# A change to a kernel

A Trainium2 kernel in raw Bass. Each change is traced through the code before it is run; then its result is given, and at the end why.

## The inputs

From the reference program:

~~~python
D_MODEL = 1024
BATCH = 1
SEQ = 256
DEPTH = 2
CHUNK = 64
N_A_LAYERS = DEPTH // 2
N_B_LAYERS = DEPTH - N_A_LAYERS
GMLP_BLOCK = 128
GMLP_WIDTH = D_MODEL
GMLP_GROUPS = 8
GMLP_GROUP_DIM = GMLP_WIDTH // GMLP_GROUPS
N_HEADS = 16
HEAD_DIM = D_MODEL // N_HEADS
LEFT_CHUNKS = 8
BAND = (LEFT_CHUNKS + 1) * CHUNK
PAD = LEFT_CHUNKS * CHUNK
REL_CLIP = 128
REL_SIZE = 2 * REL_CLIP + 1
D_FF = ((8 * D_MODEL // 3 + 127) // 128) * 128
CONV_WIDTH = 3
EPS = 1e-6
NEG_INF = -1e30
PLE_DIM = 256
SB_HEADS = 8
SB_HEAD_DIM = 64
SB_WIDTH = SB_HEADS * SB_HEAD_DIM
RW_HEADS = 8
RW_HEAD_DIM = 64
RW_WIDTH = RW_HEADS * RW_HEAD_DIM
RW_DECAY_LORA = 64
RW_AAA_LORA = 64
RW_GATE_LORA = 160
RW_GN_EPS = 64e-5
RW_IN = 3 * RW_WIDTH + RW_DECAY_LORA + RW_AAA_LORA + RW_GATE_LORA
HYB_IN = 3 * SB_WIDTH + RW_IN
HYB_OUT = SB_WIDTH + RW_WIDTH
MLA_HEADS = 16
MLA_NOPE = 64
MLA_ROPE = 32
MLA_V = 64
MLA_Q_RANK = 384
MLA_KV_RANK = 256
MLA_DOWN = MLA_Q_RANK + MLA_KV_RANK + MLA_ROPE
def setup_inputs(seed=0):
    out = dict(first_inputs(seed))
    for name, value in second_inputs(seed + 1).items():
        if name != "x":
            out[name + "_2"] = value
    return out
def setup_inputs(seed=0):
    import zlib
    import numpy as np
    out = dict(_drawn_inputs(seed))
    spreads = {}
    factors = {'a_v_norm_g': 5.007,
     'a_b_s': 7.592,
     'kv_norm_g': 8.0,
     'b_norm_g': 8.0,
     'f_conv_b': 5.26,
     'ffn_conv_b_2': 8.0,
     'ple_gate_norm_2': 5.866,
     'rw_a0_2': 4.227,
     'rw_k_k_2': 2.999,
     'rw_ln_w_2': 3.168,
     'rw_ln_b_2': 8.0,
     'mla_q_norm_2': 8.0,
     'mla_kv_norm_2': 5.198}
    for name, (base, spread) in spreads.items():
        noise = np.random.default_rng([zlib.crc32(name.encode()), seed]).standard_normal(out[name].shape)
        drawn = base * np.exp(spread * noise) if base else spread * noise
        out[name] = __import__('jax').numpy.asarray(drawn.astype(out[name].dtype))
    for name, factor in factors.items():
        out[name] = (out[name] * factor).astype(out[name].dtype)
    return out
~~~

## The kernel

This version passes the check below. Parts that the changes do not touch are left out, as marked.

~~~python
from contextlib import ExitStack
import numpy as np
import concourse.bass as bass
from concourse import mybir
F32 = mybir.dt.float32
F32R = mybir.dt.float32r
I32 = mybir.dt.int32
ALU = mybir.AluOpType
ACT = mybir.ActivationFunctionType
AX_X = mybir.AxisListType.X
P = 128
T = 256
D = 1024
KD = D // P
# ... lines 15 to 23 left out
HCON = 6 * 128 + 6 * 64
# ... lines 25 to 29 left out
DECAY = -float(np.exp(np.float64(-0.5)))
# ... lines 31 to 52 left out
N_GM, N_FF0, N_AT, N_FF1, N_FIN1, N_HY, N_FF2, N_PL0, N_ML, N_FF3, N_PL1, N_FIN2 = range(12)
EARLY = {N_GM: ("a_norm", 4), N_FF0: ("f_norm0", 2), N_AT: ("kv_norm", 3), N_FF1: ("f_norm1", 2), N_HY: ("at_norm0", 3),
         N_FF2: ("ff_norm0", 2), N_ML: ("at_norm1", 3), N_FF3: ("ff_norm1", 2)}
EARLY_AT = {n: i for i, n in enumerate(EARLY)}
SCALED_AT = {n: sum(c for m, (_, c) in EARLY.items() if m < n) for n in EARLY}
FOLDED = tuple(n for n in range(12) if n not in (N_FIN1, N_FIN2))
ADDED_BY = {n: sum(2 if m in FOLDED else 1 for m in range(n)) for n in range(12)}
# ... lines 60 to 74 left out
        return c - 4
    if c in (C0["hy"] + 9, C0["hy"] + 10):
        return 2 * C0["hy"] + 19 - c
    if C0["ml_d"] <= c < C0["ml_d"] + 3:
        return C0["ml_d"] + (c - C0["ml_d"] + 1) % 3
    if C0["ml_k"] <= c < C0["ml_q"]:
        return c + 3
    if C0["ml_q"] <= c < C0["ml_o"]:
        return c - 3
    return c
# ... lines 85 to 93 stand in the diff
            return ctx.enter_context(nc.semaphore(name))
        def sb(name, shape, dt=F32, where=ctx):
            return where.enter_context(nc.sbuf_tensor(name, shape, dt))
        raw = [sb(f"raw{i}", [P, CHUNK]) for i in range(RING)]
        w_hi = [sb(f"w_hi{i}", [P, CHUNK], F32R) for i in range(RING)]
        w_lo = [sb(f"w_lo{i}", [P, CHUNK], F32R) for i in range(RING)]
        hT = sb("hT", [P, KD, T])
        vec = sb("vec", [P, NV])
        eye_ones = sb("eye_ones", [P, 2 * P])
        rs = sb("rs", [P, T])
# ... lines 104 to 107 left out
        with ExitStack() as ph:
# ... lines 109 to 153 left out
            with ExitStack() as f:
                pl_e = sb("pl_e", [P, KD, T], where=f)
                pl_sq = sb("pl_sq", [P, KD, T], where=f)
# ... lines 157 to 176 left out
        ps = ctx.enter_context(nc.psum_tensor("ps", [P, 8, 512], F32))
        eye, ones = eye_ones[:, 0:P], eye_ones[:, P:2 * P]
        def half(bank, h):
            return ps[:, bank, T * h:T * h + T]
# ... lines 181 to 186 left out
        def rows(tile, k, n, part):
            if isinstance(k, int):
                return tile[:, k:k + n, part, :]
            return tile[:, bass.ds(k, n), part, :]
# ... lines 191 to 232 left out
            sem(n) for n in ("z_made", "log_made", "stick_made", "after_made", "arg_made", "w_made", "w_masked",
                             "sb_mixed", "sb_hi", "sb_lo")]
        (mu_ready, lora_in, w_proj, a_proj, w_arg, w_sig, a_sig, cum_made, decay_made, kk_made, kk_sq, kk_ss, kk_max,
         kk_rn, rk_made, rk_sum, factors, imdt_made, bonus_made) = [sem(n) for n in (
             "mu_ready", "lora_in", "w_proj", "a_proj", "w_arg", "w_sig", "a_sig", "cum_made", "decay_made", "kk_made",
             "kk_sq", "kk_ss", "kk_max", "kk_rn", "rk_made", "rk_sum", "factors", "imdt_made", "bonus_made")]
        mat_done = sem("mat_done")
        mat_act, mat_dve = sem("mat_act"), sem("mat_dve")
        ch_x, ch_xs, ch_u, ch_us, ch_s, ch_st, ch_y = [
            sem(n) for n in ("ch_x", "ch_xs", "ch_u", "ch_us", "ch_s", "ch_st", "ch_y")]
# ... lines 243 to 250 stand in the diff
        up_done, ml_evac, ml_rope, fold_done, kr_copied, k_evac, kv_hi, kv_lo = [
            sem(n) for n in ("up_done", "ml_evac", "ml_rope", "fold_done", "kr_copied", "k_evac", "kv_hi", "kv_lo")]
        stored = sem("stored")
        block = ctx.enter_context(nc.Block())
        def at_least(eng, s, value):
# ... lines 256 to 263 stand in the diff
            i, b = divmod(j - 3, 4)
            return slot[(1, 0, 2)[i]][:, b, :]
        def hy_bank(g):
            return g if g < 4 else g % 2
        def product_bank(i, b):
            return (2 * i + b) % 3 if i < BESIDE else 2 * ((i + 2) % 4) + b
        def early_tile(n):
            return xB if n in (N_FF1, N_HY, N_ML) else xA
        def flat(i):
            return slot[i][:].rearrange("p b t -> p (b t)")
        class Own:
            def __init__(self, eng, s):
                self.eng, self.s, self.n = eng, s, 0
            def mark(self, ins):
                ins.then_inc(self.s, 1)
                self.n += 1
                return self.n
            def wait(self, n=None):
                self.eng.wait_ge(self.s, self.n if n is None else n)
        class Chunk:
            def __init__(self, first, it=None):
                self.first, self.it, self.slot = first, it, first % RING
            def count(self, more):
                return self.first + more if self.it is None else self.it * RING + (self.first + more)
            def landed(self):
                n = 16 * (self.first // RING + 1)
                return n if self.it is None else self.it * 16 + n
            def ahead(self):
                if self.it is None and self.first + AHEAD >= NCH:
                    return None
                return Chunk(self.first + AHEAD, self.it)
# ... lines 295 to 299 left out
        def wait_up(eng, g):
            if g in ends_chunk:
                eng.wait_ge(chunk_used, ends_chunk[g] + 1)
            else:
                eng.wait_ge(up_done, g + 1 - sum(e < g for e in ends_chunk))
# ... lines 305 to 339 left out
        def _(pool):
            def add_squares(n):
                pool.wait_ge(sq_made, 4 * n + 2)
                nc.gpsimd.tensor_tensor(xt[:, 0:2, :], xt[:, 0:2, :], xt[:, 2:4, :], ALU.add).then_inc(sq_added, 1)
                if n in FOLDED:
                    pool.wait_ge(sq_made, 4 * n + 3)
                    pool.wait_ge(sq_added, ADDED_BY[n] + 1)
                    nc.gpsimd.tensor_tensor(xt[:, 0:2, :], xt[:, 0:2, :], xt[:, 4:6, :], ALU.add).then_inc(sq_added, 1)
# ... lines 348 to 353 left out
            add_squares(N_AT)
            pool.wait_ge(h_updated, 8)
            pool.dma_start(at_bias[:], rel).then_inc(bias_landed, 16)
            pool.wait_ge(sq_added, ADDED_BY[N_AT] + 2)
# ... lines 358 to 369 left out
            pool.dma_start(pl_in[:], p_t[0]).then_inc(p_landed, 16)
# ... lines 371 to 377 left out
            pool.dma_start(pl_in[:], p_t[1]).then_inc(p_landed, 16)
# ... lines 379 to 381 left out
        def _(act):
            own = Own(act, act_own)
            def split_hi(c):
                if c is None:
                    return
                act.wait_ge(raw_landed[c.slot], c.landed())
                at_least(act, chunk_used, c.count(1 - RING))
                nc.scalar.activation(w_hi[c.slot][:], raw[c.slot][:], ACT.Copy).then_inc(hi_made, 1)
            def inverse_root(dst, sums, width, made):
                own.mark(nc.scalar.activation(dst, sums, ACT.Ln, bias=col("eps"), scale=1.0 / width))
                own.wait()
                nc.scalar.activation(dst, dst, ACT.Exp, scale=-0.5).then_inc(made, 1)
# ... lines 394 to 413 left out
            def round_unit(o, dst, u):
                lo, hi = UNITS[u]
                act.wait_ge(xt_made, 8 * o + hi)
                nc.scalar.activation(dst[:, lo:hi, 0, :], xt[:, lo:hi, :], ACT.Copy).then_inc(x_hi_made, 1)
            def round_x(o, dst):
                for u in range(len(UNITS)):
                    round_unit(o, dst, u)
# ... lines 421 to 428 left out
            def ffn(f, n):
# ... lines 430 to 482 left out
                if f >= 2:
                    act.wait_ge(p_landed, 16 * (f - 1))
                    nc.scalar.activation(pl_x[:, :, 0, :], pl_in[:], ACT.Copy).then_inc(p_hi, 1)
# ... lines 486 to 530 left out
            own.mark(nc.scalar.activation(gm_x[:], ps[:, 5, 0:2], ACT.Ln, bias=col("eps"), scale=1.0 / D))
            own.wait()
            own.mark(nc.scalar.activation(gm_x[:], gm_x[:], ACT.Exp, scale=-0.5))
# ... lines 534 to 536 left out
            own.wait()
# ... lines 538 to 568 left out
            for b in range(4):
                square(N_AT, b)
            split_hi(Chunk(C0["at_k"]).ahead())
            root_norm(N_AT)
            round_x(OUT_KV, xB)
            early = EARLY[N_AT][1]
            for g in range(1, early):
                split_hi(Chunk(C0["at_k"] + g).ahead())
            def qkv_copy(g):
                act.wait_ge(chunk_used, C0["at_k"] + g + 1)
                two = ps[:, g if g < 4 else g % 2, :].rearrange("p (b t) -> p b t", b=2)
                if g < 4:
                    ins = nc.scalar.activation(at_k[:, 2 * g:2 * g + 2, :], two, ACT.Copy)
                elif g < 8:
                    ins = nc.scalar.activation(at_qT[:, 2 * (g - 4):2 * (g - 4) + 2, :], two, ACT.Copy, scale=0.125)
                else:
                    ins = nc.scalar.activation(at_v[:, :, T * (g - 8):T * (g - 7)], two, ACT.Copy)
                ins.then_inc(qkv_evac, 1)
            for g in range(5):
                if g >= early:
                    split_hi(Chunk(C0["at_k"] + g).ahead())
                else:
                    act.wait_ge(raw_scaled, SCALED_AT[N_AT] + g + 1)
                qkv_copy(g)
                if g == early - 1:
# ... lines 594 to 643 left out
            def log_parts(u):
# ... lines 645 to 648 left out
                own.mark(nc.scalar.activation(buf, z, ACT.Abs))
                own.wait()
                own.mark(nc.scalar.activation(buf, buf, ACT.Exp, scale=-1.0))
                own.wait()
# ... lines 653 to 659 left out
            def decay(dst, i, sign):
                cums = ps[:, 2:6, :].rearrange("p b (t i n) -> p b t i n", t=2, i=2)
                nc.scalar.activation(slot[dst][:].rearrange("p b (t n) -> p b t n", t=2), cums[:, :, :, i, :], ACT.Exp,
# ... lines 663 to 707 left out
            own.mark(nc.scalar.activation(slot[9][:], slot[9][:], ACT.Ln, scale=65536.0))
            own.wait()
# ... lines 710 to 727 left out
            log_parts(1)
            hy_copy(11)
            weights(0)
            split_hi(Chunk(c0 + 11).ahead())
            log_parts(2)
            weights(1)
            hy_copy(12)
            log_parts(3)
            round_sb(0)
            round_sb(1)
# ... lines 738 to 744 stand in the diff
            act.wait_ge(factors, 5)
            copy_product(0, 3)
            weights(2)
            copy_product(1, 5)
            weights(3)
            copy_product(2, 6)
            split_hi(Chunk(c0 + 12).ahead())
            round_sb(2)
# ... lines 753 to 759 stand in the diff
                nc.scalar.activation(slot[12][:, 2 * b:2 * b + 2, :],
                                     ps[:, 4 + b, :].rearrange("p (b t) -> p b t", b=2), ACT.Copy).then_inc(y_made, 1)
            for b in range(2):
                act.wait_ge(yc_made, b + 1)
                nc.scalar.activation(slot[13][:, 2 * b:2 * b + 2, :], slot[12][:, 2 * b:2 * b + 2, :],
                                     ACT.Square).then_inc(y_sq, 1)
            for b in range(2):
                act.wait_ge(y_var, b + 1)
                own.mark(nc.scalar.activation(slot[14][:, 2 * b:2 * b + 2, :],
                                              ps[:, b, :].rearrange("p (b t) -> p b t", b=2), ACT.Ln,
                                              bias=col("gn_eps")))
                own.wait()
# ... lines 772 to 779 left out
            square(N_FF2, 0)
            split_hi(Chunk(co + 2).ahead())
            for b in range(1, 4):
                square(N_FF2, b)
            split_hi(Chunk(co + 3).ahead())
            root_norm(N_FF2)
            round_x(OUT_FF2, xB)
            ffn(2, N_FF2)
            def ple(i):
                n, o = (N_PL0, OUT_PL0) if i == 0 else (N_PL1, OUT_PL1)
# ... lines 790 to 796 stand in the diff
                    else:
# ... lines 798 to 803 stand in the diff
                    c = Chunk(c0 + 1 + g)
                    if g < 3:
                        split_hi(c.ahead())
                    act.wait_ge(chunk_used, c.count(1))
                    if g >= 2:
                        act.wait_ge(h_updated, 4 * (n if i == 0 else n) + g - 1)
                    nc.scalar.activation(pl_sg[g % 2][:], ps[:, GATE_BANK[g], :].rearrange("p (b t) -> p b t", b=2),
                                         ACT.Sigmoid).then_inc(g_on, 1)
                    if g == 3:
                        nc.scalar.preload_act_table_set("natural_log_exp_and_others")
# ... lines 814 to 909 left out
        def _(dve):
            own = Own(dve, dve_own)
            def link(ins):
                own.mark(ins)
                own.wait()
            def split_lo(c):
                if c is None:
# ... lines 917 to 922 left out
            def fold_squares(n):
                dve.wait_ge(sq_made, 4 * n + 4)
                dve.wait_ge(sq_added, ADDED_BY[n] + 2)
                nc.vector.tensor_tensor(xt[:, 6:8, :], xt[:, 6:8, :], xt[:, 0:2, :], ALU.add).then_inc(sq_folded, 1)
            def refine(y, sums, width, tmp):
                link(nc.vector.tensor_tensor(tmp, y, y, ALU.mult))
                link(nc.vector.scalar_tensor_tensor(out=tmp, in0=sums, scalar=EPS * width, in1=tmp, op0=ALU.add, op1=ALU.mult))
                link(nc.vector.tensor_scalar(tmp, tmp, -0.5 / width, 1.5, ALU.mult, ALU.add))
                link(nc.vector.tensor_tensor(y, y, tmp, ALU.mult))
            def rest_x(o, dst, u):
                lo, hi = UNITS[u]
                dve.wait_ge(x_hi_made, 5 * o + u + 1)
                nc.vector.tensor_tensor(dst[:, lo:hi, 1, :], xt[:, lo:hi, :], dst[:, lo:hi, 0, :].bitcast(F32),
                                        ALU.subtract).then_inc(x_lo_made, 1)
            def rope_angles():
# ... lines 938 to 940 left out
                c2 = float(np.float32(np.round((two_pi - c1) * 2 ** 20) / 2 ** 20))
                c3 = float(np.float32(two_pi - c1 - c2))
# ... lines 943 to 945 left out
                link(nc.vector.tensor_scalar(ml_n, ml_ang, 1.0 / two_pi, col("turn"), ALU.mult, ALU.add))
                link(nc.vector.tensor_scalar(ml_n, ml_n, magic, None, ALU.add))
                link(nc.vector.tensor_scalar(ml_n, ml_n, magic, None, ALU.subtract))
                for c in (c1, c2, c3):
                    link(nc.vector.scalar_tensor_tensor(out=ml_ang, in0=ml_n, scalar=-c, in1=ml_ang, op0=ALU.mult, op1=ALU.add))
                link(nc.vector.tensor_scalar(ml_ang, ml_ang, col("phase"), None, ALU.add))
# ... lines 952 to 954 left out
            def scale_x(o, dst, gain):
                for k in range(KD):
                    nc.vector.scalar_tensor_tensor(out=xt[:, k, :], in0=hT[:, k, :], scalar=col(gain, k), in1=rs[:],
                                                   op0=ALU.mult, op1=ALU.mult).then_inc(xt_made, 1)
                    if k in rest_after:
                        rest_x(o, dst, rest_after[k])
                rest_x(o, dst, 4)
# ... lines 962 to 974 left out
            def add_quarter(b, bank):
                nc.vector.tensor_tensor(hT[:, 2 * b:2 * b + 2, :], hT[:, 2 * b:2 * b + 2, :],
                                        ps[:, bank, :].rearrange("p (b t) -> p b t", b=2),
                                        ALU.add).then_inc(h_updated, 1)
# ... lines 979 to 988 left out
            def ffn(f, n):
# ... lines 990 to 994 left out
                def convolve(acc, bank, q, off, nth):
                    for b in range(2):
                        j = q * 2 + b
                        nc.vector.scalar_tensor_tensor(out=acc[:, b, 2:T], in0=half(bank, b)[:, 0:T - 2],
                                                       scalar=dcol(f"cw{f}", j, off), in1=acc[:, b, 2:T],
                                                       op0=ALU.mult, op1=ALU.add).then_inc(tap_done, 1)
                    for b in range(2):
                        j = q * 2 + b
                        dve.wait_ge(tap_done, q * taps + (tap0 + nth + b + 1))
                        last = nc.vector.scalar_tensor_tensor(out=acc[:, b, 1:T], in0=half(bank, b)[:, 0:T - 1],
                                                              scalar=dcol(f"cw{f}", j, off + nblk),
                                                              in1=acc[:, b, 1:T], op0=ALU.mult, op1=ALU.add)
                    return last
                def product(q, par):
                    dve.wait_ge(gate_on, q + (base + 1))
                    if both:
                        dve.wait_ge(up_conv, q + (base + 1))
                        up = up_acc[par][:]
                    else:
                        up = ps[:, 2 * par, :].rearrange("p (b t) -> p b t", b=2)
                        if isinstance(q, int) and q == 0:
                            dve.wait_ge(raw_scaled, SCALED_AT[n] + 1)
                        if not isinstance(q, int) or q >= 2:
                            dve.wait_ge(hid_lo, q + (base - 1))
                    nc.vector.tensor_tensor(up_acc[par][:], up, gate_acc[par][:], ALU.mult).then_inc(prod_made, 1)
# ... lines 1020 to 1023 left out
                def pair(q, par, cu, cg, first=False):
# ... lines 1025 to 1032 left out
                    if not first:
                        product(q - 1, 1 - par)
# ... lines 1035 to 1045 left out
                product(PAIRS - 1, (PAIRS - 1) % 2)
# ... lines 1047 to 1053 left out
                if f >= 2:
                    dve.wait_ge(p_hi, f - 1)
                    nc.vector.tensor_tensor(pl_x[:, :, 1, :], pl_in[:], pl_x[:, :, 0, :].bitcast(F32),
                                            ALU.subtract).then_inc(p_lo, 1)
# ... lines 1058 to 1072 left out
                if n + 1 == N_AT:
                    split_lo(Chunk(C0["at_k"]).ahead())
            def biased_max(a, m, bias, sign):
# ... lines 1076 to 1079 left out
                for i in range(2):
                    for t, (lo, hi) in enumerate(((0, P), (P, 384))):
                        n = 4 * m + 2 * i + t
                        last = nc.vector.tensor_tensor_reduce(pr[:, i, lo:hi], ps[:, 4 + i, lo:hi], bias(i, t), sign, 3e38,
                                                              ALU.add, ALU.min, st[:, 0, n:n + 1])
# ... lines 1085 to 1125 left out
            def v_sums(g):
                dve.wait_ge(gm_evac, g + 3)
                for t in range(2):
                    own.mark(nc.vector.tensor_tensor_reduce(
                        gm_junk[:], vnat[:, t, T * g:T * g + T], vnat[:, t, T * g:T * g + T], 1.0, 0.0, ALU.mult,
                        ALU.add, gm_sum[:, 4 * t + g:4 * t + g + 1]))
                    own.wait()
# ... lines 1133 to 1136 left out
            nc.vector.tensor_reduce(gm_rs[:, 2:4], gm_sum[:].rearrange("p (t g) -> p t g", t=2), AX_X,
                                    ALU.add).then_inc(gm_sums, 1)
# ... lines 1139 to 1141 left out
            for k in range(KD):
# ... lines 1143 to 1151 left out
                link(nc.vector.scalar_tensor_tensor(
                    out=xk, in0=half(4 + k // 2, k % 2).rearrange("p (n i) -> p n i", n=2), scalar=col("a_vnorm", k),
                    in1=bsb[:, k:k + 1, :].broadcast_to([P, 2, P]), op0=ALU.mult, op1=ALU.add))
# ... lines 1155 to 1165 left out
            root(N_AT)
            refine(rs[:], half(4, 0), D, at_pr[0][:, 0, 0:T])
            scale_x(OUT_KV, xB, "kv_norm")
            early = EARLY[N_AT][1]
            def at_max(m):
                biased_max(0, m, lambda i, t: at_bias[:, 2 * m + i, P * (1 - t):T], -1.0)
            scale_early(N_AT, 0, C0["at_k"], 0)
            scale_early(N_AT, 1, C0["at_k"] + 1, 1)
            split_lo(Chunk(C0["at_k"] + 1).ahead())
            scale_early(N_AT, 2, C0["at_k"] + 2, 2)
# ... lines 1176 to 1217 left out
            for k in range(KD):
                ins = nc.vector.scalar_tensor_tensor(out=hT[:, k, :], in0=hT[:, k, :], scalar=col("fin1", k), in1=rs[:],
                                                     op0=ALU.mult, op1=ALU.mult)
                if k % 2:
                    ins.then_inc(h_updated, 1)
            nc.vector.tensor_scalar(om_mu[:], col("rw_mu", 0, 15), -1.0, 1.0, ALU.mult, ALU.add).then_inc(mu_ready, 1)
# ... lines 1224 to 1243 left out
            def add_after(u):
                dve.wait_ge(after_made, u + 1)
                nc.vector.tensor_tensor(sb_ls[u % 2][:], sb_ls[u % 2][:],
                                        ps[:, 4 + 2 * (u % 2):6 + 2 * (u % 2), 0:384], ALU.add).then_inc(arg_made, 1)
# ... lines 1248 to 1254 left out
            def shift(g):
                dve.wait_ge(hy_lin, g + 1)
                for b in range(2 if g < 7 else 1):
                    dst = mixed_block(2 * g + b)
                    last = nc.vector.scalar_tensor_tensor(out=dst[:, 1:T], in0=half(hy_bank(g), b)[:, 0:T - 1],
                                                          scalar=col("rw_mu", 2 * g + b), in1=dst[:, 1:T],
                                                          op0=ALU.mult, op1=ALU.add)
# ... lines 1262 to 1278 left out
            for t in range(2):
                dve.wait_ge(w_proj, t + 1)
                nc.vector.tensor_tensor(flat(3)[:, 512 * t:512 * t + 512], ps[:, 2 + t, :], w0b, ALU.add).then_inc(w_arg, 1)
# ... lines 1282 to 1292 left out
            for b in range(RBLK):
                own.mark(nc.vector.tensor_scalar(slot[9][:, b, :], slot[4][:, b, :], -1.0, col("rw_ka", b),
                                                 ALU.add, ALU.mult))
            own.wait()
            link(nc.vector.scalar_tensor_tensor(out=slot[1][:], in0=slot[9][:], scalar=1.0, in1=slot[1][:],
                                                op0=ALU.add, op1=ALU.mult))
# ... lines 1299 to 1309 left out
            for dst, by in ((8, 5), (4, 6), (1, 6)):
                nc.vector.tensor_tensor(slot[dst][:], slot[dst][:], slot[by][:], ALU.mult).then_inc(factors, 1)
# ... lines 1312 to 1335 left out
            def halves(i, b):
                return ps[:, product_bank(i, b), :].rearrange("p (m s) -> p m s", s=64)
            def part(d, b):
                return slot[d][:, 2 * b:2 * b + 2, :].rearrange("p b (c s) -> p (b c) s", s=64)
            def wide(mask):
                return mask.unsqueeze(1).broadcast_to([P, 8, 64])
            eye64 = hcon[:, HCON - 64:HCON]
            def masked(i, dsts):
                for b in range(2):
# ... lines 1345 to 1360 stand in the diff
            mask_weights(3)
            masked(3, ((7, m_d),))
            rest_sb(2)
            masked(4, ((10, m_dt), (15, m_ot)))
            rest_sb(3)
            masked(5, ((12, m_strict),))
            masked(6, ((13, m_incl),))
            masked(7, ((14, m_incl),))
            wait_mat(dve, 4, 4)
# ... lines 1370 to 1383 stand in the diff
            for c in range(NRCH):
                dve.wait_ge(ch_x, c + 1)
                if c == 0:
                    wait_mat(dve, 20, 2)
                nc.vector.tensor_copy(states[2], small(0)).then_inc(ch_xs, 1)
                dve.wait_ge(ch_u, c + 1)
                nc.vector.tensor_scalar(uall[:, c], small(1), -1.0, None, ALU.mult).then_inc(ch_us, 1)
                if c == NRCH - 1:
                    break
# ... lines 1393 to 1396 left out
                else:
                    link(nc.vector.tensor_tensor(states[c % 2], states[(c - 1) % 2], small(2), ALU.add))
# ... lines 1399 to 1403 left out
            for b in range(2):
                dve.wait_ge(y_rstd, b + 1)
                for k in (2 * b, 2 * b + 1):
                    own.mark(nc.vector.scalar_tensor_tensor(out=slot[15][:, k, :], in0=slot[12][:, k, :],
                                                            scalar=col("rw_lnw", k), in1=slot[14][:, k, :], op0=ALU.mult,
                                                            op1=ALU.mult))
                own.wait()
                for k in (2 * b, 2 * b + 1):
                    own.mark(nc.vector.scalar_tensor_tensor(out=slot[15][:, k, :], in0=slot[15][:, k, :],
                                                            scalar=col("rw_lnb", k), in1=slot[9][:, k, :], op0=ALU.add,
                                                            op1=ALU.add))
                own.wait()
# ... lines 1416 to 1429 left out
                    rest_early(N_FF2, g - 1)
            rest_early(N_FF2, 3)
            fold_squares(N_FF2)
            split_lo(Chunk(co + 3).ahead())
            root(N_FF2)
            scale_x(OUT_FF2, xB, "ff_norm0")
            ffn(2, N_FF2)
            def ple(i):
                n, o = (N_PL0, OUT_PL0) if i == 0 else (N_PL1, OUT_PL1)
# ... lines 1439 to 1444 stand in the diff
                    own.mark(nc.vector.scalar_tensor_tensor(out=pl_e[:, k, :], in0=half(k // 2, k % 2),
                                                            scalar=col(f"pl_norm{i}", k), in1=pl_rb[:], op0=ALU.mult,
                                                            op1=ALU.mult))
                own.wait()
                for g in range(4):
                    c = Chunk(c0 + 1 + g)
                    if g < 2:
                        split_lo(c.ahead())
                    dve.wait_ge(g_on, 4 * i + g + 1)
                    link(nc.vector.tensor_tensor(pl_sg[g % 2][:], pl_sg[g % 2][:], pl_e[:, 2 * g:2 * g + 2, :], ALU.mult))
                    nc.vector.tensor_tensor(hT[:, 2 * g:2 * g + 2, :], hT[:, 2 * g:2 * g + 2, :], pl_sg[g % 2][:],
                                            ALU.add).then_inc(h_updated, 1)
# ... lines 1457 to 1567 left out
        def _(pe):
# ... lines 1569 to 1576 left out
            def plain(out, lhsT, rhs, start=True, stop=True):
                return nc.tensor.matmul(out, lhsT, rhs, start=start, stop=stop, skip_group_check=True)
            def weight(c, i, n=1):
                return w_hi[c.slot][:, P * i:P * (i + n)], w_lo[c.slot][:, P * i:P * (i + n)]
            def keep_clock(n, bank=6):
                for _ in range(n):
                    plain(ps[:, bank, 0:P], ones, ones)
            def sum_quarters(n, quarters, idle=True):
                for b in quarters:
# ... lines 1586 to 1593 left out
                    for k in (2 * b, 2 * b + 1):
                        last = plain(half(4, 0), ones, xt[:, k, :], k == 0, k == KD - 1)
# ... lines 1596 to 1600 left out
            def sum_folded(n):
                pe.wait_ge(sq_folded, FOLD_AT[n] + 1)
                plain(half(4, 0), ones, xt[:, 6, :], True, False)
                plain(half(4, 0), ones, xt[:, 7, :], False, True).then_inc(ss_summed, 1)
            def wide_chunk(c, bank, x, ready=None, between={}, blocks=2):
                if c not in in_halves:
                    pe.wait_ge(lo_made, c.count(1))
                for k in range(KD):
                    if k in between:
                        between[k]()
                    if ready is not None:
                        ready(k, x_hi_made)
                        for part in range(2):
                            for b in range(blocks):
                                plain(half(bank, b), weight(c, 2 * k + b)[part], x[:, k, 0, :],
                                      k == 0 and b == 0 and part == 0, False)
# ... lines 1617 to 1624 left out
            def natural_chunk(c, bank, x, ready=None, between={}):
                pe.wait_ge(lo_made, c.count(1))
                for k in range(KD):
                    if k in between:
                        between[k]()
                    if ready is not None:
# ... lines 1631 to 1641 left out
            def early_ready(n):
                def ready(k, made):
                    if k % 2 == 0:
                        pe.wait_ge(raw_hi if made is x_hi_made else raw_lo, 4 * EARLY_AT[n] + k // 2 + 1)
                return ready
            def early_pair(n, ca, cb, at):
                x, ready = early_tile(n), early_ready(n)
                pe.wait_ge(lo_made, cb.count(1))
                for k in range(KD):
                    if k == at:
                        sum_folded(n)
                    ready(k, x_hi_made)
                    for bank, c in enumerate((ca, cb)):
                        for part in range(2):
                            for b in range(2):
                                plain(half(bank, b), weight(c, 2 * k + b)[part], x[:, k, 0, :],
                                      k == 0 and b == 0 and part == 0, False)
                    ready(k, x_lo_made)
                    for bank, c in enumerate((ca, cb)):
                        for b in range(2):
                            last = plain(half(bank, b), weight(c, 2 * k + b)[0], x[:, k, 1, :], False, k == KD - 1)
                        if k == KD - 1:
                            last.then_inc(chunk_used, 1)
            def ffn(f, n, o, x=xB):
                c0, base, both = C0[f"up{f}"], PAIRS * f, f < 2
                up_used = up_conv if both else prod_made
                def pair(q, par, cu, cg, ready=None):
                    if ready is None:
                        pe.wait_ge(up_used, q + (base - 1))
                    wide_chunk(cu, 2 * par, x, ready)
                    if ready is None:
                        pe.wait_ge(gate_conv, q + (base - 1))
                    wide_chunk(cg, 2 * par + 1, x)
                def down(d, c, start=False, stop=False):
                    pe.wait_ge(lo_made, c.count(1))
                    pe.wait_ge(hid_lo, d + (base + 1))
                    for b in range(KD):
                        for k in range(2):
                            if isinstance(d, int):
                                xh, xl = hid[:, 2 * d + k, 0, :], hid[:, 2 * d + k, 1, :]
                            else:
                                xh, xl = [rows(hid, d * 2 + k, 1, i).rearrange("p a t -> p (a t)") for i in range(2)]
                            last = three(half(4 + b // 2, b % 2), *weight(c, KD * k + b), xh, xl,
                                         start and k == 0 and b % 2 == 0, stop and k == 1)
# ... lines 1686 to 1692 stand in the diff
                    for j in range(2):
                        pair(it * 2 + (3 + j), (3 + j) % 2, Chunk(c0 + 6 + 2 * j, it), Chunk(c0 + 7 + 2 * j, it))
                d0 = C0[f"dn{f}"]
                down(0, Chunk(d0), start=True)
                with pe.Fori(0, 2) as it:
                    for s in range(RING):
                        down(it * RING + (1 + s), Chunk(d0 + 1 + s, it))
                down(9, Chunk(d0 + 9))
                down(10, Chunk(d0 + 10), stop=True)
            def project(name, x, ready):
# ... lines 1703 to 1711 left out
            def x_sums():
                pe.wait_ge(eye_landed, 16)
                sum_folded(N_GM)
                for t in range(2):
                    for k in (6, 7):
                        last = plain(ps[:, 5, t:t + 1], xt[:, k, P * t:P * t + P], ones[:, 0:1], k == 6 and t == 0, k == 7)
# ... lines 1718 to 1759 left out
                if m >= 2:
                    pe.wait_ge(o_lo, KD * a + m - 1)
                pt, outs = turned[a][m % len(turned[a])], [half(6 + m % 2, 0)[64 * i:64 * i + 64] for i in range(2)]
                for i in range(2):
                    plain(outs[i], v[:, 0, P * m + 64 * i:P * m + 64 * i + 64], pt[:, i, 0:T], stop=False)
                for i in range(2):
                    last = plain(outs[i][:, P:T], v[:, 1, P * m + 64 * i:P * m + 64 * i + 64], pt[:, i, T:384], start=False)
                last.then_inc(mixed, 1)
            def mixes(*ms):
                for m in ms:
# ... lines 1770 to 1776 stand in the diff
            wide_chunk(Chunk(c0 + 4), 0, xA, x_ready(OUT_Q))
            pe.wait_ge(qkv_evac, 2)
            wide_chunk(Chunk(c0 + 5), 1, xA, None, {2: lambda: scores(0), 6: lambda: scores(1)})
            pe.wait_ge(qkv_evac, 5)
            wide_chunk(Chunk(c0 + 6), 0, xA, None, {4: lambda: turn(0, 0), 5: lambda: scores(2)})
            pe.wait_ge(qkv_evac, 6)
            wide_chunk(Chunk(c0 + 7), 1, xA, None, {2: lambda: turn(0, 1), 3: lambda: scores(3), 6: lambda: turn(0, 2)})
            pe.wait_ge(qkv_evac, 7)
            natural_chunk(Chunk(c0 + 8), 0, xB, None, {1: lambda: scores(4), 5: lambda: scores(5), 6: lambda: turn(0, 3)})
            pe.wait_ge(qkv_evac, 8)
# ... lines 1787 to 1814 left out
            def stick_after(u):
                pe.wait_ge(log_made, u + 1)
                for i in range(2):
                    bank = 4 + 2 * (u % 2) + i
                    plain(ps[:, bank, 0:384], h_after, sb_l[u % 2][:, i, :], stop=False)
                    last = plain(ps[:, bank, P:T], ones, sb_l[u % 2][:, i, T:384], start=False)
# ... lines 1821 to 1842 left out
            for g in range(14):
# ... lines 1844 to 1849 left out
                if g == 0:
                    early_pair(N_HY, Chunk(c0), Chunk(c0 + 1), 5)
# ... lines 1852 to 1857 left out
                else:
                    wide_chunk(Chunk(c0 + g), hy_bank(g), xA, x_ready(OUT_HY) if g == EARLY[N_HY][1] else None,
                               stick_in.get(g, {}), blocks=1 if g == 7 else 2)
# ... lines 1861 to 1885 left out
            def product(i, lhs, rhs, needs, used=None):
                for b in range(2):
                    for j, n in needs:
                        wait_mat(pe, j, n * (b + 1))
                    if i >= BESIDE + 4:
                        wait_mat(pe, i - 4, EVACS.get(i - 4, 1) * (b + 1))
                    elif i < BESIDE and 2 * i + b >= 3:
                        j, h = divmod(2 * i + b - 3, 2)
                        wait_mat(pe, j, EVACS.get(j, 1) * (h + 1))
                    for p in (2 * b, 2 * b + 1):
                        for c in range(NRCH):
                            at = ((p % 2) * NRCH + c) * RCH
                            for hf in range(2):
                                out = ps[64 * hf:64 * hf + 64, product_bank(i, b), at:at + RCH]
                                right = eye[64 * hf:64 * hf + 64, 64 * hf:64 * hf + 64] if rhs is None else tile(rhs, hf, p, c)
                                last = plain(out, tile(lhs, hf, p, c), right)
                    last.then_inc(mat_done, 1)
            pe.wait_ge(factors, 5)
            pe.wait_ge(hy_evac, 6)
            product(0, 4, None, ())
            stick_after(2)
            product(1, 1, None, ())
            stick_after(3)
            product(2, 2, None, ())
            stick_mix(2)
            product(3, 8, 4, ())
            stick_mix(3)
            product(4, 4, 8, ())
            product(5, 1, 8, ())
            product(6, 4, 0, ())
            product(7, 1, 0, ())
            wait_mat(pe, 4, 4)
# ... lines 1918 to 1936 stand in the diff
            wait_mat(pe, 2, 2)
            def each():
                for p in range(RBLK):
                    for hf in range(2):
                        yield p, slice(64 * hf, 64 * hf + 64), hf
            def state(i, p, s):
                return flat(10)[s, 256 * i + 64 * p:256 * i + 64 * p + 64]
            co = [Chunk(C0["hy_o"] + g) for g in range(4)]
            def out_rows(g, k):
# ... lines 1946 to 1992 left out
                for k in range(4, KD):
                    if g == 0 and k % 2 == 0:
                        pe.wait_ge(ro_lo, k // 2 - 1)
                    last = out_rows(g, k)
                last.then_inc(chunk_used, 1)
            ffn(2, N_FF2, OUT_FF2)
            def ple(i):
                n, o = (N_PL0, OUT_PL0) if i == 0 else (N_PL1, OUT_PL1)
                c = Chunk(C0[f"pl_p{i}"])
# ... lines 2002 to 2008 stand in the diff
                                     k == 0, k == 1)
# ... lines 2010 to 2027 stand in the diff
                pe.wait_ge(c_evac, evacs)
                for k in ks:
                    last = plain(half(4 + j, 0), ones, xt[:, k, :], k == ks[0], k == ks[-1])
                last.then_inc(c_ss, 1)
            c0 = C0["ml_d"]
            early_pair(N_ML, Chunk(c0), Chunk(c0 + 1), 5)
            wide_chunk(Chunk(c0 + 2), 2, early_tile(N_ML), None, {5: lambda: latent_sums(1, 2)})
            for m in range(KD):
                c = Chunk(C0["ml_k"] + m // 4)
# ... lines 2037 to 2175 left out
def _constants():
    i = np.arange(P)
    s = np.arange(64)
    eye, ones = np.eye(P), np.ones((P, P))
    after = (i[:, None] > i[None, :])
# ... lines 2181 to 2189 left out
    hyc = np.concatenate([eye, ones, after, tri, head, head / 64.0, cum, cum_x] + small, 1)
# ... lines 2191 to 2272 left out
~~~

## The check

Each version is built for the chip and then run in the instruction-level simulator with its race detector on. The run must end, and the outputs must be finite and agree with the reference within bounds. A version can fail by a data race, a semaphore race, a deadlock, NaN or inf, wrong values, a read of memory that it has not written, or a refusal by the build. The simulator fills memory that was never written with NaN and refuses most reads of bytes that still belong to an earlier tile.

## Change 1, to the kernel above

~~~diff
--- before.py
+++ after.py
@@ -85,9 +85,10 @@
 LOOPED = ((2, C0["at_q"] // RING), ((C0["at_o"] + RING - 1) // RING, (C0["hy"] + 9) // RING),
           ((C0["hy"] + 10) // RING + 1, C0["ml_d"] // RING),
           ((C0["ml_o"] + RING - 1) // RING, NCH // RING), (NCH, NCH))
-BY_ACT = (0, 1, 2, 9, 11, 12, 13, 15, 17, 19, 20, 21)
+BY_ACT = (0, 1, 2, 8, 9, 11, 13, 12, 14, 15, 16, 17, 19, 20, 21)
 BY_DVE = (3, 4, 5, 6, 7, 8, 10, 14, 16, 18)
-EVACS = {4: 2, 8: 2, 14: 2, 16: 2}
+EVACS = {4: 2}
+MADE_AT = {12: 13, 13: 12}
 def build(nc, stream, x_t, vecs, wst, bsp, rel, hyc, w0, lora, mlc, pos, p_t, out):
     with ExitStack() as ctx:
         def sem(name):
@@ -243,8 +244,8 @@
         y_made, y_mean, yc_made, y_sq, y_var, y_rstd, g_proj, ro_made, ro_hi, ro_lo = [
             sem(n) for n in ("y_made", "y_mean", "yc_made", "y_sq", "y_var", "y_rstd", "g_proj", "ro_made", "ro_hi",
                              "ro_lo")]
-        p_landed, p_hi, p_lo, e_done, e_evac, e_ss, e_rs, g_on = [
-            sem(n) for n in ("p_landed", "p_hi", "p_lo", "e_done", "e_evac", "e_ss", "e_rs", "g_on")]
+        p_landed, p_hi, p_lo, e_done, e_evac, e_folded, e_ss, e_rs, g_on = [
+            sem(n) for n in ("p_landed", "p_hi", "p_lo", "e_done", "e_evac", "e_folded", "e_ss", "e_rs", "g_on")]
         ml_landed, cs_arg, cs_made, c_evac, kr_made, c_ss, c_rs, c_made, c_hi, c_lo = [
             sem(n) for n in ("ml_landed", "cs_arg", "cs_made", "c_evac", "kr_made", "c_ss", "c_rs", "c_made", "c_hi",
                              "c_lo")]
@@ -256,8 +257,9 @@
             if not isinstance(value, int) or value > 0:
                 eng.wait_ge(s, value)
         def wait_mat(eng, i, n):
-            order, s = (BY_ACT, mat_act) if i in BY_ACT else (BY_DVE, mat_dve)
-            eng.wait_ge(s, sum(EVACS.get(j, 1) * 2 for j in order[:order.index(i)]) + n)
+            for order, s in ((BY_ACT, mat_act), (BY_DVE, mat_dve)):
+                if i in order:
+                    eng.wait_ge(s, sum(EVACS.get(j, 1) * 2 for j in order[:order.index(i)]) + n)
         def mixed_block(j):
             if j < 3:
                 return gl[:, j - 1, :] if j else wlal
@@ -738,7 +740,7 @@
             hy_copy(13)
             def copy_product(i, dst):
                 for b in range(2):
-                    act.wait_ge(mat_done, 2 * i + b + 1)
+                    act.wait_ge(mat_done, 2 * MADE_AT.get(i, i) + b + 1)
                     nc.scalar.activation(slot[dst][:, 2 * b:2 * b + 2, :],
                                          ps[:, product_bank(i, b), :].rearrange("p (b t) -> p b t", b=2),
                                          ACT.Copy).then_inc(mat_act, 1)
@@ -753,7 +755,8 @@
             round_sb(3)
             split_hi(Chunk(c0 + 13).ahead())
             split_hi(Chunk(C0["hy_o"]).ahead())
-            for i, dst in ((9, 4), (11, 10), (12, 1), (13, 2), (15, 10), (17, 2), (19, 10), (20, 7), (21, 1)):
+            for i, dst in ((8, 1), (9, 4), (11, 10), (13, 2), (12, 1), (14, 4), (15, 10), (16, 11), (17, 2), (19, 10),
+                           (20, 7), (21, 1)):
                 copy_product(i, dst)
             act.wait_ge(ch_y, 1)
             for b in range(2):
@@ -790,7 +793,6 @@
                 c0 = C0[f"pl_p{i}"]
                 square_norm(n)
                 round_x(o, xA)
-                split_hi(Chunk(c0).ahead())
                 for b in range(4):
                     if b < 3:
                         act.wait_ge(e_done, 3 * i + b + 1)
@@ -798,6 +800,7 @@
                         act.wait_ge(chunk_used, c0 + 1)
                     nc.scalar.activation(pl_sq[:, 2 * b:2 * b + 2, :], ps[:, b, :].rearrange("p (b t) -> p b t", b=2),
                                          ACT.Square).then_inc(e_evac, 1)
+                split_hi(Chunk(c0).ahead())
                 act.wait_ge(e_ss, i + 1)
                 inverse_root(pl_rb[:], half(5, 1), D, e_rs)
                 for g in range(4):
@@ -1345,16 +1348,11 @@
                     dve.wait_ge(mat_done, 2 * i + b + 1)
                     for dst, mask in dsts:
                         nc.vector.tensor_tensor(part(dst, b), halves(i, b), wide(mask), ALU.mult).then_inc(mat_dve, 1)
-            def with_eye(i, dsts):
+            def with_eye(i, dst, factor):
                 for b in range(2):
                     dve.wait_ge(mat_done, 2 * i + b + 1)
-                    for dst, how in dsts:
-                        if how == 0:
-                            ins = nc.vector.tensor_copy(part(dst, b), halves(i, b))
-                        else:
-                            ins = nc.vector.scalar_tensor_tensor(out=part(dst, b), in0=halves(i, b), scalar=float(how),
-                                                                 in1=wide(eye64), op0=ALU.mult, op1=ALU.add)
-                        ins.then_inc(mat_dve, 1)
+                    nc.vector.scalar_tensor_tensor(out=part(dst, b), in0=halves(i, b), scalar=float(factor),
+                                                   in1=wide(eye64), op0=ALU.mult, op1=ALU.add).then_inc(mat_dve, 1)
             add_after(2)
             mask_weights(2)
             add_after(3)
@@ -1370,14 +1368,14 @@
             for b in range(2):
                 nc.vector.scalar_tensor_tensor(out=part(11, b), in0=part(10, b), scalar=-1.0, in1=wide(eye64),
                                                op0=ALU.mult, op1=ALU.add).then_inc(imdt_made, 1)
-            with_eye(8, ((1, 0), (2, 1)))
+            with_eye(8, 2, 1)
+            with_eye(10, 7, 1)
             split_lo(Chunk(c0 + 12).ahead())
-            with_eye(10, ((7, 1),))
+            with_eye(14, 7, -1)
+            with_eye(16, 15, 1)
+            with_eye(18, 4, 1)
             split_lo(Chunk(c0 + 13).ahead())
             split_lo(Chunk(C0["hy_o"]).ahead())
-            with_eye(14, ((4, 0), (7, -1)))
-            with_eye(16, ((11, 0), (15, 1)))
-            with_eye(18, ((4, 1),))
             states = [flat(10)[:, 256 * i:256 * i + 256].rearrange("p (b i) -> p b i", b=RBLK) for i in range(3)]
             small = lambda bank: ps[:, bank, 0:256].rearrange("p (b i) -> p b i", b=RBLK)
             uall = slot[11][:].rearrange("p c (b i) -> p c b i", b=RBLK)
@@ -1439,6 +1437,15 @@
                 c0 = C0[f"pl_p{i}"]
                 root(n)
                 scale_x(o, xA, f"pl_gnorm{i}")
+                for evacs, to, by in ((2, 0, 2), (4, 4, 6), (4, 4, 0)):
+                    dve.wait_ge(e_evac, 4 * i + evacs)
+                    if by == 0:
+                        own.wait()
+                    added = nc.vector.tensor_tensor(pl_sq[:, to:to + 2, :], pl_sq[:, to:to + 2, :],
+                                                    pl_sq[:, by:by + 2, :], ALU.add)
+                    if by:
+                        own.mark(added)
+                added.then_inc(e_folded, 1)
                 split_lo(Chunk(c0).ahead())
                 dve.wait_ge(e_rs, i + 1)
                 for k in range(KD):
@@ -1686,7 +1693,7 @@
                         if stop and b % 2 and b < KD - 1:
                             last.then_inc(down_bank, 1)
                     last.then_inc(chunk_used, 1)
-                early_pair(n, Chunk(c0), Chunk(c0 + 1), 2)
+                early_pair(n, Chunk(c0), Chunk(c0 + 1), 4)
                 pair(1, 1, Chunk(c0 + 2), Chunk(c0 + 3), x_ready(o))
                 pair(2, 0, Chunk(c0 + 4), Chunk(c0 + 5))
                 with pe.Fori(0, (PAIRS - 3) // 2) as it:
@@ -1770,7 +1777,7 @@
                     pe.wait_ge(qkv_evac, 9 + m // 2)
                     mix(0, m, at_v)
             c0 = C0["at_k"]
-            early_pair(N_AT, Chunk(c0), Chunk(c0 + 1), 3)
+            early_pair(N_AT, Chunk(c0), Chunk(c0 + 1), 5)
             wide_chunk(Chunk(c0 + 2), 2, early_tile(N_AT))
             wide_chunk(Chunk(c0 + 3), 3, xB, x_ready(OUT_KV))
             pe.wait_ge(qkv_evac, 1)
@@ -1918,19 +1925,19 @@
             product(8, 10, 7, ((3, 1), (4, 2)))
             product(9, 7, 10, ((3, 1), (4, 2)))
             wait_mat(pe, 7, 2)
-            product(10, 4, 1, ((8, 2), (9, 1)))
+            product(10, 4, 1, ((8, 1), (9, 1)))
             pe.wait_ge(sb_lo, 4)
             pe.wait_ge(imdt_made, 2)
-            product(11, 2, 11, ((8, 2),))
+            product(11, 2, 11, ((8, 1),))
+            product(13, 10, 7, ((10, 1), (11, 1)))
             product(12, 7, 10, ((10, 1), (11, 1)))
-            product(13, 1, None, ((12, 1),))
             product(14, 15, 2, ((13, 1),))
             product(15, 2, 15, ((13, 1),))
-            product(16, 10, 4, ((14, 2), (15, 1)))
-            product(17, 4, 10, ((14, 2), (15, 1)))
-            product(18, 2, 11, ((16, 2), (17, 1)))
-            product(19, 7, 1, ((14, 2), (12, 1)))
-            product(20, 15, 10, ((16, 2), (19, 1)))
+            product(16, 10, 4, ((14, 1), (15, 1)))
+            product(17, 4, 10, ((14, 1), (15, 1)))
+            product(18, 2, 11, ((16, 1), (17, 1)))
+            product(19, 7, 1, ((14, 1), (12, 1)))
+            product(20, 15, 10, ((16, 1), (19, 1)))
             product(21, 4, 7, ((18, 1), (20, 1)))
             for i in range(18, 22):
                 wait_mat(pe, i, 2)
@@ -2002,7 +2009,7 @@
                 pe.wait_ge(p_lo, i + 1)
                 pe.wait_ge(lo_made, c.count(1))
                 for b in range(KD):
-                    if b == 5:
+                    if b == 4:
                         sum_folded(n)
                     for k in range(2):
                         last = three(half(b // 2, b % 2), *weight(c, KD * k + b), pl_x[:, k, 0, :], pl_x[:, k, 1, :],
@@ -2010,18 +2017,17 @@
                     if b % 2 and b < KD - 1:
                         last.then_inc(e_done, 1)
                 last.then_inc(chunk_used, 1)
+                def e_sums():
+                    pe.wait_ge(e_folded, i + 1)
+                    plain(half(5, 1), ones, pl_sq[:, 4, :], True, False)
+                    plain(half(5, 1), ones, pl_sq[:, 5, :], False, True).then_inc(e_ss, 1)
                 for g in range(4):
                     if g == 3:
                         pe.wait_ge(e_rs, i + 1)
-                    early = {}
+                    early = {3: e_sums} if g == 1 else {}
                     if g == 3 and n + 1 not in EARLY:
                         early = {7: lambda: sum_quarters(n + 1, (0, 1))}
                     wide_chunk(Chunk(C0[f"pl_g{i}"] + g), GATE_BANK[g], xA, x_ready(o) if g == 0 else None, early)
-                    if g == 0:
-                        pe.wait_ge(e_evac, 4 * i + 4)
-                        for k in range(KD):
-                            last = plain(half(5, 1), ones, pl_sq[:, k, :], k == 0, k == KD - 1)
-                        last.then_inc(e_ss, 1)
             ple(0)
             def latent_sums(j, evacs):
                 ks = ((0, 1, 2), (3, 4))[j]
~~~

### Trace

1. Hunks in order.
- H1: `BY_ACT` gains 8, 14, 16 and puts 13 before 12; `EVACS` becomes `{4: 2}`; new `MADE_AT`.
- H2: new semaphore `e_folded`.
- H3: `wait_mat` waits on both `mat_act` and `mat_dve` for a product in both lists.
- H4: `copy_product` waits `mat_done` through `MADE_AT`.
- H5: ScalarE also copies products 8→slot 1, 14→slot 4, 16→slot 11; 13 is copied before 12.
- H6/H7: `split_hi(Chunk(c0).ahead())` moves behind the `pl_sq` squares.
- H8: `with_eye` loses its copy branch.
- H9: VectorE evacuates 8→2, 10→7, 14→7, 16→15, 18→4; `split_lo` calls move later.
- H10: VectorE folds `pl_sq` and increments `e_folded`.
- H11/H12: `early_pair` moves `sum_folded` to k=4 (ffn) and k=5 (N_AT).
- H13: new `needs` counts; `product(13, 1, None)` becomes `product(13, 10, 7)`, issued before 12.
- H14: `sum_folded` at b=4.
- H15: `e_sums` sums two folded rows inside chunk g=1.

2. Counts on `mat_act` (2 per product). Offsets: 0:0, 1:2, 2:4, 8:6, 9:8, 11:10, 13:12, 12:14, 14:16, 15:18, 16:20, 17:22, 19:24, 20:26, 21:28. ScalarE copies 0, 1, 2 and then the list 8, 9, 11, 13, 12, 14, 15, 16, 17, 19, 20, 21, the same order as `BY_ACT`. On `mat_dve`: 3:0, 4:2 (four increments), 5:6, 6:8, 7:10, 8:12, 10:14, 14:16, 16:18, 18:20. VectorE issues `masked` 3 to 7 and `with_eye` 8, 10, 14, 16, 18 with two increments each, but four for 4. Both tallies agree with the code.

3. Counts on `mat_done`. TensorE order is …11, 13, 12, 14. Product 13 gives values 25, 26 and product 12 gives 27, 28. `copy_product(13)` waits `2*12+b+1` = 25, 26; `copy_product(12)` waits 27, 28. Product 14 gives 29, 30, which both `with_eye(14)` and `copy_product(14)` wait for. These match.

4. Who reads the bank of product 8? TensorE writes `ps[:, product_bank(8, b), ...]`, eight blocks of 64 columns on both partition halves, so the whole bank, and then `last.then_inc(mat_done, 1)`: 17 for b=0, 18 for b=1.
- ScalarE: `act.wait_ge(mat_done, 2 * MADE_AT.get(i, i) + b + 1)` = 17, then `activation(slot[1][:, 0:2, :], ps[:, product_bank(8, 0), :]..., ACT.Copy)`.
- VectorE: `dve.wait_ge(mat_done, 2 * i + b + 1)` = 17, then `scalar_tensor_tensor(out=part(2, 0), in0=halves(8, 0), ...)`, where `halves` is `ps[:, product_bank(i, b), :]`.

Both read all 128 partitions of one bank. In the earlier code VectorE alone read it, twice in its own queue.

5. Does anything order those two reads? The body of `with_eye` is printed whole and has only the `mat_done` wait. `copy_product` is likewise printed whole with only that wait. Before `with_eye(8, 2, 1)` VectorE has `wait_mat(dve, 4, 4)`, which is `mat_dve >= 6`, its own semaphore, and the `imdt_made` ops. Before the list ScalarE has `round_sb(3)` and two `split_hi` calls, which wait on `raw_landed` and `chunk_used`. Neither engine waits on the other's evacuation count. The Trainium skill, "PSUM — Partial Sum Buffer", states that two engines on one bank and quadrant at once collide, that a ScalarE read against a VectorE read is included, and that colliding readers get wrong data. The two reads are released by the same value, 17, with no order between them: a PSUM bank conflict.

6. The same for the later shared products. Product 14: both engines wait 29 (b=0) and 30 (b=1). ScalarE has just finished copy 12; VectorE has just issued `split_lo(Chunk(c0 + 12).ahead())`, which concerns weight chunks. No order there either. Product 16: both wait 33 and 34; ScalarE comes from copy 15, VectorE from `with_eye(14)`. That makes six unordered pairs of reads in all.

7. Bank reuse. `BESIDE` is left out; for products 8 and up the bank is `2*((i+2)%4)+b` if `BESIDE` is at most 8. Product 13 uses the banks of 9 and waits `wait_mat(9, b+1)`. Product 12 uses the banks of 8 and waits on both engines for 8. Product 16 waits for copy 12, and 17 for copy 13. Product 18 waits on both engines for 14, and 20 on both for 16. TensorE writes into PSUM stay guarded.

8. Slot overwrites.
- Copy 8 into slot 1 follows `mat_done` 17, after products 5 and 7 read slot 1; matmuls complete in program order, per the PSUM page cited above.
- Copy 13 b=0 writes slot 2 blocks 0:2 after value 25, after product 11 read slot 2.
- Copy 12 into slot 1 follows product 10.
- `with_eye(14, 7, -1)` follows 29, after products 13 and 12 read slot 7.
- Copy 15 into slot 10 follows 31.
- Copy 16 into slot 11 follows 33, after product 11. Product 18 then reads it after waiting on both engines.

Each overwrite has its wait.

9. Value of product 13. Product 12 is `slot7.T @ slot10`; the old 13 multiplied slot 1, the copy of 12, transposed by the identity, giving `slot10.T @ slot7`. The new `product(13, 10, 7)` computes that directly, so the value is unchanged.

10. Deadlock from the moved `split_lo` calls? TensorE between products 8 and 21 waits on `sb_lo`, `imdt_made` and the two mat semaphores, not on `lo_made`. ScalarE's `split_hi` calls sit before the list as they did. No cycle shows. The body of `split_lo` is left out.

11. The `pl_sq` fold, i=0. Trip 1 waits `e_evac >= 2` and adds rows 2:4 into 0:2, marked. Trip 2 waits 4 and adds 6:8 into 4:6, marked. Trip 3 calls `own.wait()`, adds 0:2 into 4:6, and increments `e_folded`. Rows 4 and 5 then hold all eight rows. For i=1 the waits are 6, 8, 8. `e_sums` waits `e_folded >= i+1` and reads rows 4 and 5. ScalarE waits `e_ss`, and VectorE waits `e_rs`. `split_hi(Chunk(c0).ahead())` is issued before the `e_ss` wait, so the chunk it feeds is not blocked. `e_sums` uses `start=True` in bank 5 during chunk g=1; `GATE_BANK` is left out, so sharing with an open group cannot be checked.

12. H11, H12 and H14 move `sum_folded` into `half(4, 0)` among matmuls on banks 0 to 3; its `sq_folded` wait moves with it. At b=4 of `ple`, `e_done` has reached 2 and `sq_folded` comes from the norm squares issued earlier. This closes.

13. Weighing. Counts, bank reuse, slot overwrites and values hold. The one fault is the pair of unordered ScalarE and VectorE reads of one PSUM bank, first at product 8, b=0, `mat_done` 17. The missing order holds on every schedule, so the race detector should report it as a bank conflict. The remaining doubt is whether the detector counts two reads as a conflict. The forecast is a data race.

Verdict before the run: it fails with a data race (chance of passing: 30 in 100).

### Result

The version failed with a data race.

~~~text
PsumBankConflict: PSUM bank conflict (core 0): Activation READ(ps) and the earlier DVE READ(ps) both use PSUM bank 4, partitions 0-31, and nothing orders them: the earlier instruction is DVE instruction #715 and engine Activation is only synchronized with DVE instructions through #709.
Prior Instruction I-3771 : DVE TensorScalarPtr wait:S[mat_done]>=17 out=[dt.float32@slot2_set:[[1024, 128], [1, 512]]] in=[dt.float32@ps_set+2048:[[4096, 128], [1, 512]], 1, dt.float32@hcon_set+1088:[[1152, 128], [0, 8], [1, 64]]] op0=AluOpType.mult reverse0=False op1=AluOpType.add reverse1=False apply_transpose=False is_tensor_scalar_addr=False is_scalar_tensor_tensor=True is_tensor_tensor_scan=False negate_second_output=False  update:S[mat_dve]++1
Current Instruction I-1554 : ACT Activation wait:S[mat_done]>=17 out=[dt.float32@slot1_set:[[1024, 128], [1, 512]]] in=[dt.float32@ps_set+2048:[[4096, 128], [1, 512]], 0, 1, 0] func=ActivationFunctionType.Copy  update:S[mat_act]++1
~~~

## Trying a fix

Step 5 found it: DVE #715 (I-3771, `with_eye(8, 2, 1)`) and Activation I-1554 (`copy_product(8, 1)`) both wait only `mat_done` 17 on bank 4. Step 6 adds 14 and 16. Making ScalarE wait for VectorE's `mat_dve` count in `copy_product` orders all six pairs.

~~~diff
--- before.py
+++ after.py
@@ -742,4 +742,6 @@
                 for b in range(2):
                     act.wait_ge(mat_done, 2 * MADE_AT.get(i, i) + b + 1)
+                    if i in BY_DVE:
+                        act.wait_ge(mat_dve, sum(EVACS.get(j, 1) * 2 for j in BY_DVE[:BY_DVE.index(i)]) + b + 1)
                     nc.scalar.activation(slot[dst][:, 2 * b:2 * b + 2, :],
                                          ps[:, product_bank(i, b), :].rearrange("p (b t) -> p b t", b=2),
~~~

ScalarE now waits `mat_dve` 13, 14 for product 8, 17, 18 for 14 and 19, 20 for 16, each reached after VectorE's read of that half. VectorE's path to those reads needs only earlier ScalarE copies, so no cycle appears. The halves keep separate banks. The remaining risk is a second fault hidden behind this one, likely in the `pl_sq` fold or bank 5, where `GATE_BANK` is left out. Chance of passing: 85 in 100.

The patched version passed the check.

The run confirms that the reported conflict is gone and that nothing else in the change fails the check; the patched version was not run on a chip. The patch cures the fault; ScalarE's and VectorE's reads of one half can no longer overlap. "needs only earlier ScalarE copies" is too narrow: `pe.wait_ge(sb_lo, 4)` and a `split_lo` also lie on that path. A wait on `mat_act` in `with_eye` was the other place.

## Why change 1 failed

The rule comes from the Trainium skill, "PSUM — Partial Sum Buffer": two engines on one bank and quadrant at once collide, a read against a read included, with status 1004 and mostly wrong data for the readers. A chip would be harmed whenever the reads overlap. In the earlier kernel VectorE alone read the three products now shared, so its own queue kept the reads apart.

The trace in hindsight. Steps 4 and 5 decided it, and they hold. The result settles the doubt in step 13: the detector counts two reads as a conflict. Step 7 assumed the left-out `BESIDE`; the bank in the message confirms the formula for product 8. Steps 10 and 11 rested on the left-out `split_lo` body and `GATE_BANK`; the patched version keeps those lines of the change and passed. The further pairs of step 6, products 14 and 16, were not reported, as the run ended at the first; the patched version orders them by the same kind of wait, and no run tested them alone.

To carry over. When the evacuation of one PSUM bank is split between ScalarE and VectorE, check that the two reads are ordered, by one reader's wait on the other's completion semaphore or by a chain of waits that leads from one to the other, unless they keep to different 32-partition quadrants. Both waiting on the matmul's semaphore orders them after the write but not against each other.
